# A change to a kernel

A Trainium2 kernel in Tile. Each change is traced through the code before it is run; then its result is given, and at the end why.

## The inputs

From the reference program:

~~~python
D_MODEL = 1024
BATCH = 1
SEQ = 512
DEPTH = 1
DEC_BATCH = 8
DEC_SEQ = 4
PAST_LEN = 1024
PAGE_SIZE = 128
A_HEADS = 8
A_HEAD_DIM = 64
A_WIDTH = A_HEADS * A_HEAD_DIM
B_HEADS = 4
B_KEY_DIM = 128
B_VAL_DIM = 128
B_KEY_WIDTH = B_HEADS * B_KEY_DIM
B_WIDTH = B_HEADS * B_VAL_DIM
MIX_WIDTH = A_WIDTH + B_WIDTH
PROJ_SPLITS = (A_WIDTH, A_WIDTH, A_WIDTH, B_KEY_WIDTH, B_KEY_WIDTH, B_WIDTH, B_WIDTH)
IN_WIDTH = 3 * A_WIDTH + 2 * B_KEY_WIDTH + 2 * B_WIDTH
MOBA_BLOCK = 256
MOBA_TOPK = 3
Q_CHUNK = 64
HG_CHUNK = 16
N_BUCKETS = 32
REL_MAX_DIST = 4096
D_FF = 2816
NORM_EPS = 1e-6
NEG_INF = -1e30
kernel_name = 'hymba_moba_hgrn2_macaron_step'
_drawn_inputs = setup_inputs
def setup_inputs(seed: int = 0) -> dict:
    key = jax.random.key(seed)
    ks = jax.random.split(key, 24)
    n_pages = PAST_LEN // PAGE_SIZE
    n_used = DEC_BATCH * n_pages
    n_phys = n_used + n_used // 4
    def nrm(k, shape, scale):
        return scale * jax.random.normal(k, shape, jnp.float32)
    def gain(k, shape):
        return 1.0 + 0.02 * jax.random.normal(k, shape, jnp.float32)
    page_table = jax.random.permutation(ks[5], n_phys)[:n_used].reshape(DEC_BATCH, n_pages).astype(jnp.int32)
    return {
        'x_prompt': nrm(ks[0], (BATCH, SEQ, D_MODEL), 1.0),
        'x_sample': nrm(ks[1], (DEC_BATCH, DEC_SEQ, D_MODEL), 1.0),
        'cache_k': nrm(ks[2], (DEPTH, n_phys, PAGE_SIZE, A_HEADS, A_HEAD_DIM), 1.0),
        'cache_v': nrm(ks[3], (DEPTH, n_phys, PAGE_SIZE, A_HEADS, A_HEAD_DIM), 1.0),
        'state_hgrn': nrm(ks[4], (DEPTH, DEC_BATCH, B_HEADS, B_KEY_DIM, B_VAL_DIM), 0.5),
        'page_table': page_table,
        'rel_bias_table': nrm(ks[6], (N_BUCKETS, A_HEADS), 0.5),
        'lb_logits': nrm(ks[7], (DEPTH + 1, B_KEY_WIDTH), 1.0),
        'ffn1_norm': gain(ks[8], (DEPTH, D_MODEL)),
        'ffn1_gate': nrm(ks[9], (DEPTH, D_MODEL, D_FF), D_MODEL ** -0.5),
        'ffn1_up': nrm(ks[10], (DEPTH, D_MODEL, D_FF), D_MODEL ** -0.5),
        'ffn1_down': nrm(ks[11], (DEPTH, D_FF, D_MODEL), D_FF ** -0.5),
        'mix_norm': gain(ks[12], (DEPTH, D_MODEL)),
        'w_in': nrm(ks[13], (DEPTH, D_MODEL, IN_WIDTH), D_MODEL ** -0.5),
        'q_norm': gain(ks[14], (DEPTH, A_HEAD_DIM)),
        'k_norm': gain(ks[15], (DEPTH, A_HEAD_DIM)),
        'hgrn_out_norm': gain(ks[16], (DEPTH, B_WIDTH)),
        'w_out': nrm(ks[17], (DEPTH, MIX_WIDTH, D_MODEL), MIX_WIDTH ** -0.5),
        'ffn2_norm': gain(ks[18], (DEPTH, D_MODEL)),
        'ffn2_gate': nrm(ks[19], (DEPTH, D_MODEL, D_FF), D_MODEL ** -0.5),
        'ffn2_up': nrm(ks[20], (DEPTH, D_MODEL, D_FF), D_MODEL ** -0.5),
        'ffn2_down': nrm(ks[21], (DEPTH, D_FF, D_MODEL), D_FF ** -0.5),
    }
def setup_inputs(seed=0):
    import zlib
    import numpy as np
    out = dict(_drawn_inputs(seed))
    spreads = {}
    factors = {'ffn1_norm': 6.325,
     'q_norm': 200.0,
     'k_norm': 26.833,
     'hgrn_out_norm': 159.987,
     'ffn2_norm': 26.22,
     'rel_bias_table': 57.36,
     'cache_k': 3.148,
     'cache_v': 3.152}
    for name, (base, spread) in spreads.items():
        noise = np.random.default_rng([zlib.crc32(name.encode()), seed]).standard_normal(out[name].shape)
        drawn = base * np.exp(spread * noise) if base else spread * noise
        out[name] = __import__('jax').numpy.asarray(drawn.astype(out[name].dtype))
    for name, factor in factors.items():
        out[name] = (out[name] * factor).astype(out[name].dtype)
    return out
~~~

## The kernel

This version passes the check below. Parts that the changes do not touch are left out, as marked.

~~~python
from contextlib import ExitStack
import numpy as np
import concourse.bacc as bacc
import concourse.bass as bass
import concourse.tile as tile
from concourse import mybir
from concourse.bass_utils import run_bass_kernel_spmd
F32 = mybir.dt.float32
F32R = mybir.dt.float32r
I32 = mybir.dt.int32
U8 = mybir.dt.uint8
AF = mybir.ActivationFunctionType
ALU = mybir.AluOpType
AX = mybir.AxisListType
PSUM = bass.MemoryType.PSUM
DRAM = bass.MemoryType.DRAM
D = 1024
KD = D // 128
SEQ = 512
DB = 8
DS = 4
NS = DB * DS
T = SEQ + NS
HT = T // 2
FF = 2816
NFF = FF // 128
FGROUPS = ((0, 8), (8, 8), (16, 6))
AW = 512
HEADS = 8
HD = 64
BH = 4
PAST = 1024
PAGE = 128
NPHYS = 80
EPS = 1e-6
NEG = -1e30
SCALE = HD ** -0.5
COLS = {"qa": 0, "ka": 512, "va": 1024, "qb": 1536, "fb": 2048, "ib": 2560, "gb": 3072}
BUCKET_STARTS = (16, 23, 32, 46, 64, 91, 128, 182, 256, 363, 512, 725, 1024)
RLEN = 1155
RTOP = 1027
RWIN = 639
MAGIC = 1597463007.0
NZ = 4
OVER = 0.0027
MANUAL = True
PRIO = {"head": 4, "prompt": 1, "rest": 2, "score": 0}
IN_ORDER = [(n, int(j)) for n, j in (x.split(":") for x in (
# ... lines 49 to 78 left out
class Engine:
    BASE = {"dve": 0.07, "act": 0.1, "pool": 0.15}
    ELEM = {"dve": 1.04e-3, "act": 0.83e-3, "pool": 2.0e-3}
    def __init__(self, order, part, real):
        self.order, self.part, self.real = order, part, real
    @staticmethod
    def tensors(args, kw):
        for x in list(args) + list(kw.values()):
            t = getattr(x, "tensor", x)
            if hasattr(t, "name") and hasattr(x, "shape"):
                yield t.name
    @staticmethod
    def free(ap):
        n = 1
        for d in ap.shape[1:]:
            n *= d
        return n
    def __getattr__(self, op):
        real = getattr(self.real, op)
        def call(*args, **kw):
            r = real(*args, **kw)
            names = list(self.tensors(args, kw))
            if op == "dma_start":
                self.order.dma(self.part, 4 * args[1].shape[0] * self.free(args[1]), names)
            elif op == "indirect_dma_start":
                self.order.dma(self.part, 4 * args[0].shape[0] * self.free(args[0]),
                               names + [args[3].ap.tensor.name], 1.0)
            else:
                self.order.spend(self.part, self.cost(op, args, kw), names, op)
            return r
# ... lines 109 to 124 left out
class Order:
    def __init__(self):
        self.free = dict.fromkeys(("pe", "dve", "act", "pool", "sp", "dma"), 0.0)
        self.written, self.touched, self.slots = {}, {}, {}
        self.t = 0.0
        self.count = 0
        self.chains = []
    def arrival(self, tile):
        self.t = max(self.t, self.written.get(tile.tensor.name, 0.0))
    def born(self, pool, tag, bufs, name):
        q = self.slots.setdefault((id(pool), tag), [])
        if len(q) == bufs:
            old = q.pop(0)
            self.written[name] = self.touched[name] = self.touched.get(old, 0.0)
        q.append(name)
    def start(self, part, names):
        s = self.free[part]
        for i, n in enumerate(names):
            t = self.touched.get(n, 0.0) if i == 0 else self.written.get(n, 0.0)
            s = max(s, t + 0.1)
        return s
# ... lines 146 to 163 left out
    def dma(self, part, size, names, cost=0.06):
        s = self.start(part, names)
        self.free[part] = s + cost
        e = max(self.free["dma"], s + cost + 1.5) + size / 330e3
        self.free["dma"] = e
        for n in names:
            self.touched[n] = max(e, self.touched.get(n, 0.0))
        self.written[names[0]] = e + 0.3
    def spawn(self, gen, prio=0):
        self.count += 1
        c = {"gen": gen, "ready": self.t, "prio": prio, "wait": None, "n": self.count}
        self.chains.append(c)
    def step(self, c):
        self.t = c["ready"]
        try:
            c["wait"] = next(c["gen"])
        except StopIteration:
            self.chains.remove(c)
        c["ready"] = self.t
    def run(self, backbone):
        wait, done = None, False
        def able(c):
            return c["wait"] is None or c["wait"]()
        while not done or self.chains:
            now = self.free["pe"]
            ready = [c for c in self.chains if able(c)]
            due = [c for c in ready if c["ready"] <= now]
            if due:
                self.step(min(due, key=lambda c: (c["prio"], c["n"])))
            elif not done and (wait is None or wait()):
                self.t = 0.0
                try:
                    wait = next(backbone)
                except StopIteration:
                    done = True
            else:
                assert ready, "every chain waits for another"
                c = min(ready, key=lambda c: c["ready"])
                self.free["pe"] = max(now, c["ready"])
                self.step(c)
class Core:
    def __init__(self, nc, order):
        self.tensor = Engine(order, "pe", nc.tensor)
        self.vector = Engine(order, "dve", nc.vector)
        self.scalar = Engine(order, "act", nc.scalar)
        self.gpsimd = Engine(order, "pool", nc.gpsimd)
        self.sync = Engine(order, "sp", nc.sync)
        self.allow_non_contiguous_dma = nc.allow_non_contiguous_dma
class Build:
    def __init__(self, tc, a, o, ctx):
        self.tc, self.a, self.o, self.ctx = tc, a, o, ctx
        self.order = Order()
        self.nc = Core(tc.nc, self.order)
        self.n = 0
    def tl(self, pool, shape, tag, dt=F32, bufs=1):
        self.n += 1
        t = pool.tile(list(shape), dt, name=f"{tag}_{self.n}", tag=tag, bufs=bufs)
        self.order.born(pool, tag, bufs, t.name)
        return t
    def mm2(self):
        return self.tl(self.ps, [128, 2, 512], "mm", bufs=2)
    def sm(self):
        return self.tl(self.ps, [128, 512], "sm", bufs=4)
    @staticmethod
    def halves(x):
        return x.rearrange("p (h t) -> p h t", h=2)
    @staticmethod
    def tiles(x):
        return x.rearrange("p (i c) -> p i c", i=4)
    def weight_blocks(self):
        a, out = self.a, []
        def block(m, r0, nk, c0):
            out.append((m[r0:r0 + 128 * nk, c0:c0 + 128], nk))
        def ffn(p):
            for g0, ng in FGROUPS:
                for f in range(g0, g0 + ng):
                    block(a[p + "_gate"][0], 0, KD, 128 * f)
                    block(a[p + "_up"][0], 0, KD, 128 * f)
                for m in range(KD):
                    block(a[p + "_down"][0], 128 * g0, ng, 128 * m)
        ffn("ffn1")
        for n, j in IN_ORDER:
            block(a["w_in"][0], 0, KD, COLS[n] + 128 * j)
        for m in range(KD):
            block(a["w_out"][0], 0, KD, 128 * m)
        ffn("ffn2")
        return out
    def w_dma(self):
        if self.w_loaded < len(self.blocks):
            src, nk = self.blocks[self.w_loaded]
            raw = self.tl(self.wp, [128, 8, 128], "raw", bufs=2)
            self.nc.sync.dma_start(raw[:, :nk], src.rearrange("(k p) m -> p k m", p=128))
            self.w_raw.append((raw, nk))
            self.w_loaded += 1
    def w_split(self):
        if self.w_raw:
            nc = self.nc
            raw, nk = self.w_raw.pop(0)
            hi = self.tl(self.wp, [128, 8, 128], "whi", F32R, bufs=2)
            lo = self.tl(self.wp, [128, 8, 128], "wlo", F32R, bufs=2)
            nc.scalar.copy(hi[:, :nk], raw[:, :nk])
            nc.vector.tensor_tensor(lo[:, :nk], raw[:, :nk], hi[:, :nk].bitcast(F32), op=ALU.subtract)
            self.w_ready.append((hi, lo))
    def weights_start(self):
        self.blocks = self.weight_blocks()
        self.w_loaded, self.w_raw, self.w_ready = 0, [], []
        self.w_dma()
        self.w_dma()
    def next_w(self, ahead=True):
        if not self.w_ready:
            self.w_split()
            self.w_dma()
        w = self.w_ready.pop(0)
        if ahead:
            self.w_split()
            self.w_dma()
        return w
    def gemm_unit(self, ps, w, k, x, first, last):
        nc = self.nc
        (hi, lo), (xh, xl) = w, x
        for i, (ww, xx) in enumerate(((hi, xh), (hi, xl), (lo, xh))):
            for h in range(2):
                nc.tensor.matmul(ps[:, h, :HT], ww[:, k], xx[:, h * HT:(h + 1) * HT],
                                 start=first and i == 0, stop=last and i == 2)
    def gemm(self, ps, x, nk, order=None):
        w = self.next_w()
        ks = order or range(nk)
        for n, k in enumerate(ks):
            self.gemm_unit(ps, w, k, x[k], n == 0, n == nk - 1)
            yield
    def split_x(self, src, k, scale, pool=None):
        nc = self.nc
        hi = self.tl(pool or self.xp, [128, T], f"xh{k}", F32R)
        lo = self.tl(pool or self.xp, [128, T], f"xl{k}", F32R)
        if scale is None:
            nc.scalar.copy(hi, src)
            nc.vector.tensor_tensor(lo, src, hi.bitcast(F32), op=ALU.subtract)
        else:
            nc.scalar.activation(hi, src, AF.Identity, scale=scale)
            nc.vector.scalar_tensor_tensor(lo, src, scale, hi.bitcast(F32), op0=ALU.mult, op1=ALU.subtract)
        return hi, lo
    def rsqrt(self, src, scale, n, tag):
        nc = self.nc
        v = self.tl(self.sp, [128, n], "v_" + tag)
        nc.vector.tensor_scalar(v, src, scale, EPS, op0=ALU.mult, op1=ALU.add)
        yi = self.tl(self.sp, [128, n], "y_" + tag, I32, bufs=2)
        t = self.tl(self.sp, [128, n], "t_" + tag)
        nc.vector.tensor_scalar(yi, v.bitcast(I32), 1, None, op0=ALU.logical_shift_right)
        nc.vector.tensor_scalar(yi, yi, -1.0, MAGIC, op0=ALU.mult, op1=ALU.add)
        y = yi.bitcast(F32)
        for _ in range(3):
            nc.vector.tensor_tensor(t, y, y, op=ALU.mult)
            nc.vector.scalar_tensor_tensor(t, t, -0.5, v, op0=ALU.mult, op1=ALU.mult)
            nc.vector.scalar_tensor_tensor(y, t, 1.5, y, op0=ALU.add, op1=ALU.mult)
        return y
    TOK0 = (0, 128, 256, 384, T - 128)
    def norm_add(self, m, x):
        nc = self.nc
        if m == 0:
            self.sq = self.tl(self.sp, [128, T], "sqsum")
            nc.scalar.activation(self.sq, x, AF.Square)
        else:
            s = self.tl(self.sp, [128, T], "sq1", bufs=2)
            nc.scalar.activation(s, x, AF.Square)
            nc.gpsimd.tensor_tensor(self.sq, self.sq, s, op=ALU.add)
    def norm(self):
        nc = self.nc
        self.R = None
        yield
        pa, pb = self.sm(), self.sm()
        for i, t0 in enumerate(self.TOK0):
            p = pa[:, 128 * i:128 * i + 128] if i < 4 else pb[:, :128]
            nc.tensor.matmul(p, self.sq[:, t0:t0 + 128], self.ones, start=True, stop=True)
        v = self.tl(self.sp, [128, 5], "nv")
        nc.vector.tensor_copy(v[:, :4], self.tiles(pa)[:, :, 0])
        nc.vector.tensor_copy(v[:, 4:], pb[:, :1])
        r = self.rsqrt(v, 1.0 / D, 5, "n")
        yield
        pa, pb = self.sm(), self.sm()
        for i in range(5):
            p = pa[:, 128 * i:128 * i + 128] if i < 4 else pb[:, :128]
            nc.tensor.matmul(p, r[:, i:i + 1].to_broadcast([128, 128]), self.ident, start=True, stop=True)
        R = self.tl(self.sp, [128, T], "R")
        nc.vector.tensor_copy(R[:, :SEQ], pa)
        nc.scalar.copy(R[:, SEQ:], pb[:, 96:128])
        self.R = R
    def have_R(self):
        return self.R is not None
    def ffn(self, pool, x, xg, done, first=None):
        nc = self.nc
        for g0, ng in FGROUPS:
            hs = []
            for f in range(g0, g0 + ng):
                if f == 0 and first:
                    pg = self.tl(pool, [128, T], "t_g", bufs=2)
                    pu = self.tl(pool, [128, T], "t_u")
                    for d, p in ((pg, first[0]), (pu, first[1])):
                        nc.scalar.copy(self.halves(d), p[:, :, :HT])
                    pg, pu = self.halves(pg), self.halves(pu)
                else:
                    pg = self.mm2()
                    yield from self.gemm(pg, xg, KD)
                yield self.have_R
                t = self.tl(pool, [128, T], "t_g", bufs=2)
                nc.vector.tensor_tensor(self.halves(t), pg[:, :, :HT], self.halves(self.R), op=ALU.mult)
                s = self.tl(pool, [128, T], "t_s", bufs=2)
                nc.scalar.activation(s, t, AF.Silu)
                nc.vector.tensor_tensor(s, s, self.R, op=ALU.mult)
                if f or not first:
                    pu = self.mm2()
                    yield from self.gemm(pu, xg, KD)
                h = self.tl(pool, [128, T], "t_h", bufs=2)
                nc.vector.tensor_tensor(self.halves(h), pu[:, :, :HT], self.halves(s), op=ALU.mult)
                hi = self.tl(pool, [128, T], f"hh{f - g0}", F32R)
                lo = self.tl(pool, [128, T], f"hl{f - g0}", F32R)
                nc.scalar.copy(hi, h)
                nc.vector.tensor_tensor(lo, h, hi.bitcast(F32), op=ALU.subtract)
                hs.append((hi, lo))
            for m in range(KD):
                pd = self.mm2()
                yield from self.gemm(pd, hs, ng)
                nc.vector.scalar_tensor_tensor(self.halves(x[m]), pd[:, :, :HT], 0.5, self.halves(x[m]),
                                               op0=ALU.mult, op1=ALU.add)
                if g0 + ng == NFF:
                    done(m)
    def setup(self):
        nc, a, ctx, tc = self.nc, self.a, self.ctx, self.tc
        self.cp = ctx.enter_context(tc.tile_pool(name="const", bufs=1))
        self.sp = ctx.enter_context(tc.tile_pool(name="small", bufs=1))
        self.wp = ctx.enter_context(tc.tile_pool(name="weights", bufs=1))
        self.xp = ctx.enter_context(tc.tile_pool(name="xg", bufs=1))
        self.ps = ctx.enter_context(tc.tile_pool(name="psum", bufs=1, space=PSUM))
        self.dp = ctx.enter_context(tc.tile_pool(name="scratch", bufs=1, space=DRAM))
        fc = self.cp.tile([128, 142], F32, name="fc")
        nc.sync.dma_start(fc, a["fconst"])
        self.ident = fc[:, :128]
        self.bones = fc[:, 128:130]
        self.iota4 = fc[:, 130:134]
        self.bmask = fc[:32, 134:142]
        self.ones = self.cp.tile([128, 128], F32, name="ones")
        nc.vector.memset(self.ones, 1.0)
        self.gains = self.cp.tile([128, 3, KD], F32, name="gains")
    def small(self, rp):
        nc, a = self.nc, self.a
        loads = []
        def load(dst, src):
            loads.append((dst, src))
        self.lm = self.cp.tile([128, 7, 64], U8, name="lm")
        self.lmi = rp.tile([128, 7, 64], I32, name="lmi")
        load(self.lmi, a["lmask"].rearrange("p (l c) -> p l c", l=7))
        self.qkg = self.cp.tile([128, 2], F32, name="qkg")
        for i, n in enumerate(("k_norm", "q_norm")):
            for h in range(2):
                load(self.qkg[64 * h:64 * h + 64, i:i + 1], a[n].rearrange("l d -> d l"))
        self.gkrow = self.cp.tile([128, 2, HD], F32, name="gkrow")
# ... lines 419 to 421 left out
        self.hgain = self.cp.tile([128, BH], F32, name="hgain")
        load(self.hgain, a["hgrn_out_norm"].rearrange("l (h v) -> v (l h)", h=BH))
        self.lbl = self.cp.tile([128, 2, BH], F32, name="lbl")
        for i in range(2):
            load(self.lbl[:, i], a["lb_logits"][i].rearrange("(h k) -> k h", h=BH))
        self.pt = self.cp.tile([128, DB], I32, name="pt")
# ... lines 428 to 431 left out
        self.ic = self.cp.tile([128, 5], I32, name="ic")
        load(self.ic, a["iconst"])
        self.tab = rp.tile([33, HEADS], F32, name="tab")
        nc.gpsimd.memset(self.tab[32:33], NEG)
        load(self.tab[:32], a["rel_bias_table"])
        self.oh = rp.tile([33, RLEN], F32, name="oh")
        load(self.oh, a["onehot"])
        self.rs = rp.tile([HEADS, RLEN], F32, name="rsb")
        for dst, src in loads:
# ... lines 441 to 447 left out
    def small_setup(self):
# ... lines 449 to 451 left out
        mx = self.cp.tile([128, BH], F32, name="lbmax")
        nc.vector.tensor_tensor(mx, lbl[:, 0], lbl[:, 1], op=ALU.max)
        for i in range(2):
            nc.vector.tensor_tensor(lbl[:, i], lbl[:, i], mx, op=ALU.subtract)
        nc.scalar.activation(lbl, lbl, AF.Exp)
        nc.vector.tensor_tensor(mx, lbl[:, 0], lbl[:, 1], op=ALU.add)
        nc.vector.reciprocal(mx, mx)
        fs = self.cp.tile([128, 3, BH], F32, name="fscale")
        nc.vector.scalar_tensor_tensor(fs[:, 0], lbl[:, 1], 0.5, mx, op0=ALU.mult, op1=ALU.mult)
        nc.vector.tensor_scalar(fs[:, 1], fs[:, 0], -1.0, 1.0, op0=ALU.mult, op1=ALU.add)
        nc.vector.tensor_scalar(fs[:, 2], fs[:, 0], -1.0, None, op0=ALU.mult)
        self.fs = fs
        self.idx = self.cp.tile([128, DB, 4], I32, name="idx")
        for q in range(4):
            nc.vector.scalar_tensor_tensor(self.idx[:, :, q], self.pt, 64.0,
                                           self.ic[:, q:q + 1].to_broadcast([128, DB]), op0=ALU.mult, op1=ALU.add)
        for c0 in range(0, RLEN, 512):
            n = min(512, RLEN - c0)
            p = self.sm()
            nc.tensor.matmul(p[:HEADS, :n], self.tab, self.oh[:, c0:c0 + n], start=True, stop=True)
            nc.vector.tensor_copy(self.rs[:, c0:c0 + n], p[:HEADS, :n])
        rd = self.dp.tile([HEADS, RLEN], F32, name="rbias")
        nc.sync.dma_start(rd, self.rs)
        self.rp = self.dp.tile([HEADS, 128, RWIN], F32, name="rprompt")
        nc.sync.dma_start(self.rp, bass.AP(tensor=rd.tensor, offset=rd.offset + RLEN - RWIN,
                                           ap=[[RLEN, HEADS], [0, 128], [1, RWIN]]))
        self.rq = self.dp.tile([HEADS, DS, RLEN], F32, name="rsample")
        nc.sync.dma_start(self.rq, bass.AP(tensor=rd.tensor, offset=rd.offset,
                                           ap=[[RLEN, HEADS], [0, DS], [1, RLEN]]))
    def load_x(self, p, x):
        nc, a = self.nc, self.a
        gr = p.tile([3 * KD, 128], F32, name="grow")
        for i, n in enumerate(("ffn1_norm", "mix_norm", "ffn2_norm")):
            nc.scalar.dma_start(gr[KD * i:KD * i + KD], a[n].rearrange("l (k p) -> (l k) p", p=128))
        s = p.tile([NS, D], F32, name="xins")
        nc.scalar.dma_start(s, a["x_sample"].rearrange("b t d -> (b t) d"))
        xin = p.tile([128, 4, D], F32, name="xin")
        src = a["x_prompt"][0].rearrange("(i p) d -> p i d", p=128)
        for c in range(0, D, 256):
            nc.sync.dma_start(xin[:, :, c:c + 256], src[:, :, c:c + 256])
            if c == 0:
                self.weights_start()
        g = self.sm()
        nc.tensor.transpose(g[:, :3 * KD], gr, self.ident[:3 * KD, :3 * KD])
        nc.vector.tensor_copy(self.gains.rearrange("p a k -> p (a k)"), g[:, :3 * KD])
        pss = self.sm()
        for k in range(KD):
            nc.tensor.transpose(pss[:, NS * k:NS * k + NS], s[:, 128 * k:128 * k + 128], self.ident[:NS, :NS])
        for k in range(KD):
            nc.scalar.copy(x[k][:, SEQ:], pss[:, NS * k:NS * k + NS])
        xg = []
        self.w_split()
        self.w_split()
        first = [(self.mm2(), self.w_ready.pop(0)) for _ in range(2)]
        def product(k):
            for ps, w in first:
                self.gemm_unit(ps, w, k, xg[k], k == 0, k == KD - 1)
        for k in range(KD):
            ps = self.sm()
            for i in range(4):
                nc.tensor.transpose(ps[:, 128 * i:128 * i + 128], xin[:, i, 128 * k:128 * k + 128], self.ident)
            if k % 2:
                nc.vector.tensor_copy(x[k][:, :SEQ], ps)
            else:
                nc.scalar.copy(x[k][:, :SEQ], ps)
            xg.append(self.split_x(x[k], k, self.gains[:, 0, k:k + 1]))
            self.norm_add(k, x[k])
            if k:
                product(k - 1)
        product(KD - 1)
        self.w_dma()
        self.w_dma()
        return xg, [ps for ps, _ in first]
    def ffn1(self, xspill):
        nc = self.nc
        with self.tc.tile_pool(name="ffn1", bufs=1) as pool, self.tc.tile_pool(name="relb", bufs=1) as rp:
            x = [pool.tile([128, T], F32, name=f"x{k}") for k in range(KD)]
            with self.tc.tile_pool(name="xin", bufs=1) as p:
                xg, first = self.load_x(p, x)
            self.order.spawn(self.norm())
            self.R = None
            self.order.spawn(self.small(rp))
            out = []
            def done(m):
                out.append(self.split_x(x[m], m, self.gains[:, 1, m:m + 1]))
                self.norm_add(m, x[m])
                nc.sync.dma_start(xspill[m], x[m])
            yield from self.ffn(pool, x, xg, done, first)
        self.R = None
        self.order.spawn(self.norm())
        self.xg = out
    def project(self, pool, tag, scale=None, bufs=1):
        nc = self.nc
        ps = self.mm2()
        yield from self.gemm(ps, self.xg, KD)
        yield self.have_R
        z = self.tl(pool, [128, T], tag, bufs=bufs)
        if scale is None:
            nc.vector.tensor_tensor(self.halves(z), ps[:, :, :HT], self.halves(self.R), op=ALU.mult)
        else:
            nc.vector.scalar_tensor_tensor(self.halves(z), ps[:, :, :HT], scale, self.halves(self.R),
                                           op0=ALU.mult, op1=ALU.mult)
        return z
    def to_tokens(self, z, dst, dst_s, eng=None):
        nc = self.nc
        ps, p2 = self.sm(), self.sm()
        for i in range(4):
            nc.tensor.transpose(ps[:, 128 * i:128 * i + 128], z[:, 128 * i:128 * i + 128], self.ident)
        nc.tensor.transpose(p2[:NS, :128], z[:, SEQ:], self.ident)
        nc.scalar.copy(dst, self.tiles(ps))
        nc.vector.tensor_copy(dst_s, p2[:NS, :128])
    def pair_qk(self, j, zk, zq):
        nc, mp = self.nc, self.mp
# ... lines 565 to 615 left out
    def pair_v(self, j, z):
        nc, mp = self.nc, self.mp
        yield
        vt = self.tl(mp, [128, 4, 128], "vt", bufs=2)
        self.to_tokens(z, vt, self.vs[:, 128 * j:128 * j + 128])
        nc.sync.dma_start(self.o["v_prompt"][0, 0].rearrange("(i p) h d -> p i (h d)", p=128)
                          [:, :, 128 * j:128 * j + 128], vt)
        self.vts[j] = vt
        self.nv += 1
        self.z_free += 1
        if self.nv == 4:
            nc.sync.dma_start(self.o["v_sample"][0].rearrange("b t h d -> (b t) (h d)"), self.vs)
    def bias_load(self, j):
        for hh in range(2):
            B = self.tl(self.mp, [128, 512], f"bias{hh}", bufs=self.NBIAS)
            self.nc.sync.dma_start(B, bass.AP(tensor=self.rp.tensor,
                                              offset=self.rp.offset + (2 * j + hh) * 128 * RWIN + 127,
                                              ap=[[RWIN - 1, 128], [1, 512]]))
            self.bias[2 * j + hh] = B
    def prompt_tile(self, j, i):
        nc, mp = self.nc, self.mp
# ... lines 637 to 641 left out
        for hh in range(2):
# ... lines 643 to 655 left out
        for hh in range(2):
# ... lines 657 to 674 left out
    def prompt_pair(self, j):
        yield lambda: self.nqk > j and self.nv > j and self.done_prompt >= j
        for i in range(4):
            self.order.spawn(self.prompt_tile(j, i), PRIO["prompt"])
        yield lambda: self.ntile[j] == 4
        if j + self.NBIAS < 4:
            self.bias_load(j + self.NBIAS)
        self.done_prompt += 1
    def sample_setup(self):
        nc, mp = self.nc, self.mp
        self.KS = mp.tile([128, 4, NS], F32, name="KS")
        self.QB = mp.tile([128, DB * 32 + 24], F32, name="QB")
        nc.gpsimd.memset(self.QB, 0.0)
        self.vs = mp.tile([NS, 512], F32, name="vs")
        self.AS = mp.tile([128, 4, NS], F32, name="AS")
        sb = mp.tile([128, PAST + DS], F32, name="sbias")
# ... lines 691 to 700 left out
        self.sbias = sb
    def gather(self, src, b, q, tag, bufs):
        t = self.tl(self.mp, [128, 1024], tag, bufs=bufs)
        rows = src[0].rearrange("n (r s) h d -> (n r) (s h d)", s=2)
        self.nc.gpsimd.indirect_dma_start(t, None, rows,
                                          bass.IndirectOffsetOnAxis(ap=self.idx[:, b, q:q + 1], axis=0))
        return t.rearrange("p (s c) -> p s c", s=2)
    def load_k(self, b, q):
        self.kq[b, q] = self.gather(self.a["cache_k"], b, q, "K", self.NK)
    def load_v(self, b, q):
        self.vq[b, q] = self.gather(self.a["cache_v"], b, q, "V", self.NV)
    @staticmethod
    def ahead(b, q, n):
        x = 4 * b + q + n
        return (x // 4, x % 4) if x < 4 * DB else None
    def sample_scores(self, b):
        nc, mp = self.nc, self.mp
        SC = self.tl(mp, [128, PAST + NS], "SC", bufs=2)
        G = self.tl(mp, [128, 5, 4], "G", bufs=2)
        for q in range(4):
            K = self.kq.pop((b, q))
            self.order.arrival(K)
            yield
            KT = self.tl(mp, [128, 4, 2, 128], "KT", bufs=self.NKT)
# ... lines 725 to 737 left out
            S = self.sm()[:, :256]
# ... lines 739 to 752 left out
    def sample_rest(self, b):
        nc, mp = self.nc, self.mp
        SC, G = self.scored.pop(b)
# ... lines 756 to 764 left out
        blocks = SC[:, :PAST].rearrange("p (i n q) -> p n i q", i=8, n=4)
# ... lines 766 to 774 left out
        PT = self.tl(mp, [128, 8 * 32 + 24], "PT")
        nc.gpsimd.memset(PT[:, 256:], 0.0)
        PO = self.tl(mp, [NS, 32 + 24], "PO")
# ... lines 778 to 785 left out
        ps = self.sm()
# ... lines 787 to 795 left out
        for q in range(4):
# ... lines 797 to 799 left out
            V = self.vq.pop((b, q))
# ... lines 801 to 816 left out
        for hh in range(2):
# ... lines 818 to 821 left out
    def first_gathers(self):
        yield lambda: self.nqk >= 3
        for i in range(self.NK):
            self.load_k(i // 4, i % 4)
        yield lambda: self.nqk == 4
        for i in range(self.NV):
            self.load_v(i // 4, i % 4)
    def samples_scores(self):
        yield lambda: self.nqk == 4
        for b in range(DB):
            if b >= 2:
                yield lambda b=b: self.soft_done >= b - 1
            yield from self.sample_scores(b)
            yield
    def samples_rest(self):
        for b in range(DB):
            yield lambda b=b: b in self.scored and self.nv == 4
            yield from self.sample_rest(b)
            yield
    def hgrn_head(self, h, zf, zq, zi):
        nc, mp, a = self.nc, self.mp, self.a
# ... lines 843 to 853 left out
        V = self.tl(mp, [128, 4, 128], "hV")
# ... lines 855 to 860 left out
        def lr(x, n, w):
            v = x[:, :n].rearrange("p (m two w) -> p m two w", two=2, w=w)
            return v[:, :, 0], v[:, :, 1]
        def prepare(lv):
            w = 1 << lv
            n = T if lv < 2 else SEQ
            if lv == 0:
                KH = k
            else:
                KH = self.tl(mp, [128, T], "hkh", bufs=2)
# ... lines 871 to 874 left out
            QH = self.tl(mp, [128, T // 2], "hqh", bufs=2)
# ... lines 876 to 883 left out
        at = self.tl(mp, [128, 4, 128], "at")
# ... lines 885 to 892 left out
        ps, p2 = self.sm(), self.sm()
# ... lines 894 to 901 left out
        for lv in range(9):
            w = 1 << lv
            KH, QH = hold
# ... lines 905 to 959 left out
        sq = self.tl(self.sp, [128, T], "sq1", bufs=2)
# ... lines 961 to 974 left out
        ps = self.sm()
# ... lines 976 to 980 left out
        for g in range(2):
# ... lines 982 to 987 left out
            if g == 0:
# ... lines 989 to 996 left out
                if h in self.rec_set:
                    nc.vector.scalar_tensor_tensor(rec[:, :SEQ], p1, gn, rec[:, :SEQ], op0=ALU.mult, op1=ALU.mult)
                    nc.vector.scalar_tensor_tensor(rs, x, gn, rs, op0=ALU.mult, op1=ALU.mult)
                else:
                    nc.scalar.activation(rec[:, :SEQ], p1, AF.Identity, scale=gn)
                    nc.vector.tensor_scalar(rs, x, gn, None, op0=ALU.mult)
                self.rec_set.add(h)
                self.recd.add(h)
            ps = self.sm()
            nc.tensor.matmul(ps, kts, vm.rearrange("p b v -> p (b v)"), start=True, stop=True)
            nc.vector.tensor_tensor(s, s, ps.rearrange("p (b v) -> p b v", b=4), op=ALU.add)
            nc.sync.dma_start(self.o["state_sample"][0, 4 * g:4 * g + 4, h].rearrange("b k v -> k b v"), s)
        self.heads_done = h + 1
    def gate(self, j, z):
        nc = self.nc
        first = j not in self.rec_set
        t = self.rec[j] if first else self.tl(self.sp, [128, T], "sq1", bufs=2)
        nc.scalar.activation(t, z, AF.Tanh)
        nc.vector.scalar_tensor_tensor(t, t, 1.0, z, op0=ALU.add, op1=ALU.mult)
        if not first:
            nc.vector.tensor_tensor(self.rec[j], self.rec[j], t, op=ALU.mult)
        self.rec_set.add(j)
        self.gated.add(j)
    def heads(self):
        for h in range(BH):
            yield lambda h=h: h in self.zs
            yield from self.hgrn_head(h, *self.zs.pop(h))
            yield
    def split_mixed(self, parts):
        nc = self.nc
        for ready, k in parts:
            yield ready
            if k < 4:
                nc.vector.tensor_copy(self.attn[k][:, SEQ:], self.AS[:, k])
            self.mixed[k] = self.split_x(self.attn[k] if k < 4 else self.rec[k - 4], k, None)
    NBIAS, NK, NV, NKT = 1, 3, 3, 1
    def mix(self):
        nc = self.nc
        with self.tc.tile_pool(name="mix", bufs=1) as mp:
            self.mp = mp
            self.attn = [mp.tile([128, T], F32, name=f"attn{j}") for j in range(4)]
            self.rec = [mp.tile([128, T], F32, name=f"rec{j}") for j in range(4)]
            self.pair, self.vts, self.bias, self.kq, self.vq = {}, {}, {}, {}, {}
            self.scored, self.zs = {}, {}
            self.ntile = [0] * 4
# ... lines 1042 to 1056 left out
            for n, j in IN_ORDER:
                if n == "gb":
                    yield lambda: self.z_used - self.z_free < NZ
                    z = yield from self.project(mp, "z", 0.5, bufs=NZ)
                    self.z_used += 1
                    self.z_free += 1
                    self.gate(j, z)
                    continue
                if n in ("ka", "va"):
                    yield lambda j=j: j < 2 or self.done_prompt >= j - 1
                if n != "gb":
                    yield lambda: self.z_used - self.z_free < NZ
                z = yield from self.project(mp, "z", 0.5 if n in ("fb", "qb") else None, bufs=NZ)
                self.z_used += 1
                zp[n, j] = z
# ... lines 1072 to 1075 left out
                elif n == "ib":
                    self.zs[j] = (zp["fb", j], zp["qb", j], z)
            self.mixed = {}
            parts = [(lambda h=h: h in self.gated and h in self.recd, 4 + h) for h in range(3)]
            parts += [(lambda: self.rest_done == DB and self.done_prompt == 4, j) for j in range(4)]
            parts += [(lambda: 3 in self.gated and 3 in self.recd, 7)]
            self.order.spawn(self.split_mixed(parts), 1)
            self.wo = [(m, self.mm2(), self.next_w(m == 0)) for m in range(2)]
            LAG = 3
            for n in range(KD + LAG):
                for m, ps, w in self.wo:
                    i = n - LAG * m
                    if 0 <= i < KD:
                        k = parts[i][1]
                        yield lambda i=i: len(self.mixed) > i
                        self.gemm_unit(ps, w, k, self.mixed[k], i == 0, i == KD - 1)
                        yield
                if n == KD - 1:
                    self.w_split()
                    self.w_dma()
            yield lambda: self.heads_done == BH
            self.mix_order = [k for _, k in parts]
    def ffn2(self, xspill):
        nc = self.nc
        with self.tc.tile_pool(name="ffn2", bufs=1) as pool:
            x = [pool.tile([128, T], F32, name=f"y{k}") for k in range(KD)]
            for k in range(KD):
                nc.sync.dma_start(x[k], xspill[k])
            xg = []
            for m in range(KD):
                if m < 2:
                    ps = self.wo[m][1]
                else:
                    ps = self.mm2()
                    yield from self.gemm(ps, self.mixed, KD, self.mix_order)
                nc.vector.tensor_tensor(self.halves(x[m]), ps[:, :, :HT], self.halves(x[m]), op=ALU.add)
                xg.append(self.split_x(x[m], m, self.gains[:, 2, m:m + 1], pool))
                self.norm_add(m, x[m])
            self.R = None
            self.order.spawn(self.norm())
            out = self.o["y_prompt"][0].rearrange("(i p) d -> p i d", p=128)
            out_s = self.o["y_sample"].rearrange("b t d -> (b t) d")
            def store(m):
                yield
                y = self.tl(pool, [128, 4, 128], "yt", bufs=2)
                ys = self.tl(pool, [NS, 128], "ys", bufs=2)
                self.to_tokens(x[m], y, ys)
                nc.sync.dma_start(out[:, :, 128 * m:128 * m + 128], y)
                nc.sync.dma_start(out_s[:, 128 * m:128 * m + 128], ys)
                self.stored += 1
            self.stored = 0
            yield from self.ffn(pool, x, xg, lambda m: self.order.spawn(store(m)))
            yield lambda: self.stored == KD
    def run(self):
        self.setup()
        xspill = [self.dp.tile([128, T], F32, name=f"xs{k}") for k in range(KD)]
        def backbone():
            yield from self.ffn1(xspill)
            yield from self.mix()
            yield from self.ffn2(xspill)
        if MANUAL:
            with self.tc.manual_schedule():
                self.order.run(backbone())
        else:
            self.order.run(backbone())
OUTPUTS = {
    "y_prompt": (1, SEQ, D), "y_sample": (DB, DS, D),
    "k_prompt": (1, 1, SEQ, HEADS, HD), "v_prompt": (1, 1, SEQ, HEADS, HD),
    "state_prompt": (1, 1, BH, 128, 128),
# ... lines 1145 to 1147 left out
def kernel(**inputs):
# ... lines 1149 to 1152 left out
    a = {n: nc.dram_tensor(n, list(v.shape), mybir.dt.from_np(v.dtype), kind="ExternalInput").ap()
         for n, v in arrays.items()}
    o = {n: nc.dram_tensor(n, list(s), F32, kind="ExternalOutput").ap() for n, s in OUTPUTS.items()}
# ... lines 1156 to 1161 left out
~~~

## The check

Each version is built for the chip and then run in the instruction-level simulator with its race detector on. The run must end, and the outputs must be finite and agree with the reference within bounds. A version can fail by a data race, a semaphore race, a deadlock, NaN or inf, wrong values, a read of memory that it has not written, or a refusal by the build. The simulator fills memory that was never written with NaN and refuses most reads of bytes that still belong to an earlier tile. Tile gives a tile its slot at its first write; tiles of one tag take their slots in the order in which the code first writes them, while other ready work may be reordered; a deadlock over slots is found when the kernel is built.

## Change 1, to the kernel above

~~~diff
--- before.py
+++ after.py
@@ -1,4 +1,4 @@
-from contextlib import ExitStack
+from contextlib import ExitStack, contextmanager
 import numpy as np
 import concourse.bacc as bacc
 import concourse.bass as bass
@@ -214,16 +214,28 @@
         self.tc, self.a, self.o, self.ctx = tc, a, o, ctx
         self.order = Order()
         self.nc = Core(tc.nc, self.order)
-        self.n = 0
+        self.n = self.nmm = self.nsm = 0
+        self.px_kind = None
     def tl(self, pool, shape, tag, dt=F32, bufs=1):
         self.n += 1
         t = pool.tile(list(shape), dt, name=f"{tag}_{self.n}", tag=tag, bufs=bufs)
         self.order.born(pool, tag, bufs, t.name)
         return t
     def mm2(self):
-        return self.tl(self.ps, [128, 2, 512], "mm", bufs=2)
+        self.nmm += 1
+        pool = self.px if self.px_kind == "mm" and self.nmm % 2 else self.ps
+        return self.tl(pool, [128, 2, 512], "mm")
     def sm(self):
+        self.nsm += 1
+        if self.px_kind == "sm" and self.nsm % 3 == 0:
+            return self.tl(self.px, [128, 512], "sm", bufs=2)
         return self.tl(self.ps, [128, 512], "sm", bufs=4)
+    @contextmanager
+    def psum_rest(self, kind):
+        with self.tc.tile_pool(name="psum_" + kind, bufs=1, space=PSUM) as self.px:
+            self.px_kind = kind
+            yield
+            self.px_kind = None
     @staticmethod
     def halves(x):
         return x.rearrange("p (h t) -> p h t", h=2)
@@ -264,11 +276,21 @@
             nc.scalar.copy(hi[:, :nk], raw[:, :nk])
             nc.vector.tensor_tensor(lo[:, :nk], raw[:, :nk], hi[:, :nk].bitcast(F32), op=ALU.subtract)
             self.w_ready.append((hi, lo))
-    def weights_start(self):
-        self.blocks = self.weight_blocks()
-        self.w_loaded, self.w_raw, self.w_ready = 0, [], []
-        self.w_dma()
-        self.w_dma()
+    def first_weights(self):
+        nc = self.nc
+        src, nk = self.blocks[self.w_loaded]
+        self.w_loaded += 1
+        raw = self.tl(self.wp, [128, 8, 128], "raw", bufs=2)
+        hi = self.tl(self.wp, [128, 8, 128], "whi", F32R, bufs=2)
+        lo = self.tl(self.wp, [128, 8, 128], "wlo", F32R, bufs=2)
+        parts = [slice(i, i + nk // 2) for i in (0, nk // 2)]
+        def load(i):
+            nc.sync.dma_start(raw[:, parts[i]], src.rearrange("(k p) m -> p k m", p=128)[:, parts[i]])
+        def split(i):
+            k = parts[i]
+            nc.scalar.copy(hi[:, k], raw[:, k])
+            nc.vector.tensor_tensor(lo[:, k], raw[:, k], hi[:, k].bitcast(F32), op=ALU.subtract)
+        return (hi, lo), load, split
     def next_w(self, ahead=True):
         if not self.w_ready:
             self.w_split()
@@ -325,7 +347,7 @@
         else:
             s = self.tl(self.sp, [128, T], "sq1", bufs=2)
             nc.scalar.activation(s, x, AF.Square)
-            nc.gpsimd.tensor_tensor(self.sq, self.sq, s, op=ALU.add)
+            (nc.vector if m == KD - 1 else nc.gpsimd).tensor_tensor(self.sq, self.sq, s, op=ALU.add)
     def norm(self):
         nc = self.nc
         self.R = None
@@ -349,36 +371,49 @@
         self.R = R
     def have_R(self):
         return self.R is not None
+    def hidden(self, pool, i, pg):
+        nc = self.nc
+        t = self.tl(pool, [128, T], "t_g", bufs=2)
+        nc.vector.tensor_tensor(self.halves(t), pg[:, :, :HT], self.halves(self.R), op=ALU.mult)
+        s = self.tl(pool, [128, T], "t_s", bufs=2)
+        nc.scalar.activation(s, t, AF.Silu)
+        nc.vector.tensor_tensor(s, s, self.R, op=ALU.mult)
+        def then(pu):
+            h = self.tl(pool, [128, T], "t_h", bufs=2)
+            nc.vector.tensor_tensor(self.halves(h), pu[:, :, :HT], self.halves(s), op=ALU.mult)
+            hi = self.tl(pool, [128, T], f"hh{i}", F32R)
+            lo = self.tl(pool, [128, T], f"hl{i}", F32R)
+            nc.scalar.copy(hi, h)
+            nc.vector.tensor_tensor(lo, h, hi.bitcast(F32), op=ALU.subtract)
+            return hi, lo
+        return then
     def ffn(self, pool, x, xg, done, first=None):
         nc = self.nc
         for g0, ng in FGROUPS:
             hs = []
+            late = []
             for f in range(g0, g0 + ng):
                 if f == 0 and first:
-                    pg = self.tl(pool, [128, T], "t_g", bufs=2)
-                    pu = self.tl(pool, [128, T], "t_u")
-                    for d, p in ((pg, first[0]), (pu, first[1])):
+                    for tag, p in zip(("t_s", "t_h"), first):
+                        d = self.tl(pool, [128, T], tag, bufs=2)
                         nc.scalar.copy(self.halves(d), p[:, :, :HT])
-                    pg, pu = self.halves(pg), self.halves(pu)
-                else:
-                    pg = self.mm2()
-                    yield from self.gemm(pg, xg, KD)
-                yield self.have_R
-                t = self.tl(pool, [128, T], "t_g", bufs=2)
-                nc.vector.tensor_tensor(self.halves(t), pg[:, :, :HT], self.halves(self.R), op=ALU.mult)
-                s = self.tl(pool, [128, T], "t_s", bufs=2)
-                nc.scalar.activation(s, t, AF.Silu)
-                nc.vector.tensor_tensor(s, s, self.R, op=ALU.mult)
-                if f or not first:
+                        late.append(self.halves(d))
+                    continue
+                pg = self.mm2()
+                yield from self.gemm(pg, xg, KD)
+                if late or self.R is None:
                     pu = self.mm2()
                     yield from self.gemm(pu, xg, KD)
-                h = self.tl(pool, [128, T], "t_h", bufs=2)
-                nc.vector.tensor_tensor(self.halves(h), pu[:, :, :HT], self.halves(s), op=ALU.mult)
-                hi = self.tl(pool, [128, T], f"hh{f - g0}", F32R)
-                lo = self.tl(pool, [128, T], f"hl{f - g0}", F32R)
-                nc.scalar.copy(hi, h)
-                nc.vector.tensor_tensor(lo, h, hi.bitcast(F32), op=ALU.subtract)
-                hs.append((hi, lo))
+                    yield self.have_R
+                    if late:
+                        hs.append(self.hidden(pool, 0, late[0])(late[1]))
+                        late = []
+                    hs.append(self.hidden(pool, f - g0, pg)(pu))
+                    continue
+                then = self.hidden(pool, f - g0, pg)
+                pu = self.mm2()
+                yield from self.gemm(pu, xg, KD)
+                hs.append(then(pu))
             for m in range(KD):
                 pd = self.mm2()
                 yield from self.gemm(pd, hs, ng)
@@ -487,44 +522,77 @@
         nc.scalar.dma_start(s, a["x_sample"].rearrange("b t d -> (b t) d"))
         xin = p.tile([128, 4, D], F32, name="xin")
         src = a["x_prompt"][0].rearrange("(i p) d -> p i d", p=128)
-        for c in range(0, D, 256):
-            nc.sync.dma_start(xin[:, :, c:c + 256], src[:, :, c:c + 256])
-            if c == 0:
-                self.weights_start()
+        def load(c, n):
+            nc.sync.dma_start(xin[:, :, c:c + n], src[:, :, c:c + n])
+        self.blocks = self.weight_blocks()
+        self.w_loaded, self.w_raw, self.w_ready = 0, [], []
+        w = [self.first_weights() for _ in range(2)]
+        load(0, 128)
+        w[0][1](0)
+        load(128, 128)
+        w[0][1](1)
+        w[1][1](0)
+        load(256, 256)
+        w[1][1](1)
+        load(512, 256)
+        load(768, 256)
         g = self.sm()
         nc.tensor.transpose(g[:, :3 * KD], gr, self.ident[:3 * KD, :3 * KD])
         nc.vector.tensor_copy(self.gains.rearrange("p a k -> p (a k)"), g[:, :3 * KD])
+        turned, xg = {}, []
+        def turn(k):
+            if k < KD:
+                turned[k] = ps = self.sm()
+                for i in range(4):
+                    nc.tensor.transpose(ps[:, 128 * i:128 * i + 128], xin[:, i, 128 * k:128 * k + 128], self.ident)
+        def take(k):
+            if k % 2:
+                nc.vector.tensor_copy(x[k][:, :SEQ], turned[k])
+            else:
+                nc.scalar.copy(x[k][:, :SEQ], turned[k])
+            xg.append(self.split_x(x[k], k, self.gains[:, 0, k:k + 1]))
+        turn(0)
         pss = self.sm()
         for k in range(KD):
             nc.tensor.transpose(pss[:, NS * k:NS * k + NS], s[:, 128 * k:128 * k + 128], self.ident[:NS, :NS])
+        xs = p.tile([128, KD, NS], F32, name="xs")
+        nc.vector.tensor_copy(xs, pss[:, :KD * NS].rearrange("p (k t) -> p k t", k=KD))
         for k in range(KD):
-            nc.scalar.copy(x[k][:, SEQ:], pss[:, NS * k:NS * k + NS])
-        xg = []
+            nc.gpsimd.tensor_copy(x[k][:, SEQ:], xs[:, k])
+        turn(1)
+        w[0][2](0)
+        take(0)
+        ps = [self.mm2(), self.mm2()]
+        LAG = 3
+        for n in range(KD + LAG):
+            turn(n + 2)
+            if n == 1:
+                w[0][2](1)
+            if n + 1 < KD:
+                take(n + 1)
+            if n == 1:
+                w[1][2](0)
+            if n == 2:
+                w[1][2](1)
+            if n < KD:
+                self.norm_add(n, x[n])
+            for m in range(2):
+                k = n - LAG * m
+                if 0 <= k < KD:
+                    self.gemm_unit(ps[m], w[m][0], k, xg[k], k == 0, k == KD - 1)
+                if n == 4 and m == 0:
+                    self.w_dma()
+                    self.w_dma()
+                if n == KD - 1 and m == 0:
+                    self.w_split()
         self.w_split()
-        self.w_split()
-        first = [(self.mm2(), self.w_ready.pop(0)) for _ in range(2)]
-        def product(k):
-            for ps, w in first:
-                self.gemm_unit(ps, w, k, xg[k], k == 0, k == KD - 1)
-        for k in range(KD):
-            ps = self.sm()
-            for i in range(4):
-                nc.tensor.transpose(ps[:, 128 * i:128 * i + 128], xin[:, i, 128 * k:128 * k + 128], self.ident)
-            if k % 2:
-                nc.vector.tensor_copy(x[k][:, :SEQ], ps)
-            else:
-                nc.scalar.copy(x[k][:, :SEQ], ps)
-            xg.append(self.split_x(x[k], k, self.gains[:, 0, k:k + 1]))
-            self.norm_add(k, x[k])
-            if k:
-                product(k - 1)
-        product(KD - 1)
         self.w_dma()
         self.w_dma()
-        return xg, [ps for ps, _ in first]
+        return xg, ps
     def ffn1(self, xspill):
         nc = self.nc
-        with self.tc.tile_pool(name="ffn1", bufs=1) as pool, self.tc.tile_pool(name="relb", bufs=1) as rp:
+        with self.tc.tile_pool(name="ffn1", bufs=1) as pool, self.tc.tile_pool(name="relb", bufs=1) as rp, \
+                self.psum_rest("mm"):
             x = [pool.tile([128, T], F32, name=f"x{k}") for k in range(KD)]
             with self.tc.tile_pool(name="xin", bufs=1) as p:
                 xg, first = self.load_x(p, x)
@@ -1032,7 +1100,7 @@
     NBIAS, NK, NV, NKT = 1, 3, 3, 1
     def mix(self):
         nc = self.nc
-        with self.tc.tile_pool(name="mix", bufs=1) as mp:
+        with self.tc.tile_pool(name="mix", bufs=1) as mp, self.psum_rest("sm"):
             self.mp = mp
             self.attn = [mp.tile([128, T], F32, name=f"attn{j}") for j in range(4)]
             self.rec = [mp.tile([128, T], F32, name=f"rec{j}") for j in range(4)]
@@ -1080,31 +1148,24 @@
             parts += [(lambda: self.rest_done == DB and self.done_prompt == 4, j) for j in range(4)]
             parts += [(lambda: 3 in self.gated and 3 in self.recd, 7)]
             self.order.spawn(self.split_mixed(parts), 1)
-            self.wo = [(m, self.mm2(), self.next_w(m == 0)) for m in range(2)]
-            LAG = 3
-            for n in range(KD + LAG):
-                for m, ps, w in self.wo:
-                    i = n - LAG * m
-                    if 0 <= i < KD:
-                        k = parts[i][1]
-                        yield lambda i=i: len(self.mixed) > i
-                        self.gemm_unit(ps, w, k, self.mixed[k], i == 0, i == KD - 1)
-                        yield
-                if n == KD - 1:
-                    self.w_split()
-                    self.w_dma()
+            self.wo = self.mm2()
+            w = self.next_w()
+            for i, (_, k) in enumerate(parts):
+                yield lambda i=i: len(self.mixed) > i
+                self.gemm_unit(self.wo, w, k, self.mixed[k], i == 0, i == KD - 1)
+                yield
             yield lambda: self.heads_done == BH
             self.mix_order = [k for _, k in parts]
     def ffn2(self, xspill):
         nc = self.nc
-        with self.tc.tile_pool(name="ffn2", bufs=1) as pool:
+        with self.tc.tile_pool(name="ffn2", bufs=1) as pool, self.psum_rest("mm"):
             x = [pool.tile([128, T], F32, name=f"y{k}") for k in range(KD)]
             for k in range(KD):
-                nc.sync.dma_start(x[k], xspill[k])
+                nc.gpsimd.dma_start(x[k], xspill[k])
             xg = []
             for m in range(KD):
-                if m < 2:
-                    ps = self.wo[m][1]
+                if m == 0:
+                    ps = self.wo
                 else:
                     ps = self.mm2()
                     yield from self.gemm(ps, self.mixed, KD, self.mix_order)
~~~

### Trace

1. The diff, hunk by hunk.
- Import: `contextmanager`.
- `mm2`/`sm`/`psum_rest`: tag `mm` in `ps` drops to one buffer; pool `px` gives a second `mm` or two more `sm`.
- `first_weights`: replaces `weights_start`; tags `raw`, `whi`, `wlo`, loaded and split in halves.
- `norm_add`: the last add moves to VectorE.
- `hidden`/`ffn`: the first products are parked in `t_s` and `t_h`, with a `late` path.
- `load_x`: new load order, `turn`, `take`, tile `xs`, LAG 3, new places for `w_dma` and `w_split`.
- `ffn1`, `mix`, `ffn2`: `psum_rest` added.
- `mix` tail: one early `wo`; `ffn2` loads `xspill` from GpSimd and treats only m == 0 specially.

2. PSUM space. One [128,2,512] fp32 tile is 4 KiB per partition, two banks. `ps` holds 2 + 4 = 6 banks. `px` adds 2 for "mm", or 2 × 1 for "sm". The total is 8, which the Trainium skill's PSUM page gives as the bank count. It fits.

3. Can `mm2` need three tiles at once? With kind "mm", odd `nmm` takes `px` and even takes `ps`. Calls 1 and 2 are the two products of `load_x`; both are copied out by `nc.scalar.copy(self.halves(d), p[:, :, :HT])` before calls 3 and 4 (f=1). After f=1, `hidden` reads both before call 5. Counts: ffn1 makes 2 + 42 + 24 = 68, mix makes 28 + 1, so `wo` is call 97 in `ps`. In ffn2, m=1 is call 98, also in `ps`, behind the residual add that reads `wo`. No call waits for its own later reader.

4. `sm` rotation in `load_x` (four slots): g, turn0, pss, turn1, turn2 (g's slot, already copied), turn3 (turn0's, `take(0)` written), turn4 (pss's, copied to `xs`), turn5 (turn1's, taken at n=0). Turn7 at n=5 takes turn3's slot, taken at n=2. In mix every third call goes to two `px` slots and the others to four, so each slot returns after six calls rather than four. That is looser than before.

5. Operands. `nc.gpsimd.tensor_copy(x[k][:, SEQ:], xs[:, k])` reads SBUF: the PSUM bank was first copied by VectorE. The last `norm_add` runs VectorE on SBUF. The ffn2 loads from GpSimd are plain fp32 DMAs. All are legal.

6. Are the halves of the first weights written before use? nk = 8, parts 0:4 and 4:8. Product 0 uses k=0 at n=0 after `w[0][2](0)`, and k=4 at n=4 after `w[0][2](1)` at n=1. Product 1 uses k=0 at n=3 after its half 0 at n=1, and k=4 at n=7 after half 1 at n=2. Each byte has a writer ahead of its reader. In each product only k=0, i=0 carries `start`, and the two products use separate banks.

7. `late` path: f=0 parks gate in `t_s` and up in `t_h`. `hidden(pool, 0, late[0])` takes a second `t_s`, then a second `t_h`. The next `hidden` asks for a third `t_s`, whose slot holds `late[0]`, read already. The third `t_h` replaces `late[1]`, also read. Two buffers suffice.

8. Weight slots, `whi`/`wlo` with `bufs=2`. hi1 and hi2 come from `first_weights`. At n=4 two `w_dma` calls load raw3 and raw4. At n=7, after product 0's last unit, `w_split` writes hi3 into hi1's slot. After the loop `w_split` writes hi4 into hi2's slot, behind product 1's last unit at n=10. Both are sound. Then raw5 and raw6 are loaded. `w_ready` now holds [hi3, hi4].

9. What does the first `next_w` in `ffn` do? `w_ready` is not empty, so `w = self.w_ready.pop(0)` gives hi3. With `ahead` true, `self.w_split()` requests hi5 and writes `nc.scalar.copy(hi[:, :nk], raw[:, :nk])`. The two slots hold hi3 and hi4, neither read by any matmul yet. The `gemm_unit` calls that read hi3 are written after this copy. Before the change both ready entries were popped in `load_x`, so `next_w` found `w_ready` empty: it split one, popped it and split one ahead, two live tiles. Now three are wanted.

10. Does the excess drain? Each call pops one and splits one: entry 2, after pop 1, after split 2. `w_dma` keeps `w_raw` at 2. So for up f=1, hi6 wants hi4's slot before hi4 is read, and so on through ffn1 and mix. The excess stays until the block list ends.

11. Is that only a stall? hi5's copy on ScalarE must await all hi3 readers, the 48 matmuls of gate f=1. The subtraction for lo5 on VectorE reads hi5, so VectorE stops too. `run` uses `manual_schedule()`, so the written order is the intended order; if slots are granted strictly in it, hi5 can never get one. If instead only each engine keeps its order, TensorE can finish gate f=1 unless something in that stretch needs ScalarE or VectorE.

12. Does something need them? The chains are interleaved between gemm units. `norm` sends matmuls of `self.sq`, then VectorE copies and `rsqrt` behind lo5, then matmuls reading `r`. If those last ones land before gate f=1 ends, the cycle is: r matmul → VectorE → lo5 → hi5 copy → last gate matmul → behind the r matmul. The model may place them later, in up f=1, where that cycle does not close. `Order.born` gives hi5 the time of hi3's past touches only, so the planner does not see the wait.

13. Later stretches. In mix the same excess spans 28 projections with head, prompt and sample chains between units. For example `to_tokens` needs PSUM slots freed by ScalarE and VectorE copies queued behind a blocked split, while TensorE must pass those transposes to finish the gemm. `sm` has six slots, so many requests inside one projection meet this. Under `manual_schedule()` ScalarE and VectorE keep their written order, so a blocked split holds all that follows. Bodies of several chains are left out; the slot excess in `next_w` does not rest on them.

14. Other places, briefly. The mix tail removes the second early `wo`, and `next_w()` there splits ahead with the same excess. At `psum_rest("sm")` exit, `heads_done == BH` and all of `mixed` are awaited, so `px` tiles are finished. Reusing banks across pools leaves ordering to tile releases.

15. Forecast. The leading fault is in `load_x`: the second `w_split` now leaves two ready splits unconsumed, and `next_w` asks for a third from two slots before issuing the reader that frees one. Under strict order this blocks at the first gemm; under per-engine order it closes through the interleaved chains. The expected failure is a slot deadlock, with a small chance that the schedule slips past every cycle.

Verdict before the run: it deadlocks (chance of passing: 10 in 100).

### Result

The version deadlocked.

~~~text
DeadlockException: Deadlock detected!
Tile whi_467_4384 (needed by I-4386, InstTensorCopy from kernel.py::99) is waiting for a slot of tag 'whi' of pool 'weights' (bufs=2); all of that tag's slots are held by whi_450_4241, whi_457_4293.
Tile raw_469_4388 (needed by I-4389, InstDMACopy from kernel.py::99) is waiting for a slot of tag 'raw' of pool 'weights' (bufs=2); all of that tag's slots are held by raw_452_4245, raw_459_4297.
If the tiles on a line above must be live at the same time, raise bufs= for their tag or give some of them another tag.
  line 1217, in kernel: with tile.TileContext(nc) as tc, ExitStack() as ctx:
~~~

## Trying a fix

Steps 8 to 10 found it: two ready splits after `load_x`. `whi_467_4384` is the third, with `whi_450_4241` and `whi_457_4293` holding both slots; `raw_469_4388` waits behind it. A repair must leave one ready split and two raws, so the trailing split and one load go.

~~~diff
--- before.py
+++ after.py
@@ -586,6 +586,4 @@
                 if n == KD - 1 and m == 0:
                     self.w_split()
-        self.w_split()
-        self.w_dma()
         self.w_dma()
         return xg, ps
~~~

After `load_x` one split is ready and two raws are loaded. Each `next_w` pops the ready split and puts the next one into the slot of a weight whose matmuls are all already written, so two buffers suffice through ffn1, mix and ffn2. Keeping both loads would have made three raws for two slots. The remaining risk is a later fault in mix or ffn2, such as the single `mm` buffer meeting left-out chains; that seems unlikely. Chance of passing: 85 in 100.

The patched version passed the check.

The run confirms that `load_x` may hand over one ready split; the patched version was not run on a chip. It cures the fault and gives up one split and one load made ahead. "A repair must leave one ready split and two raws" is too strong: `next_w` could instead split only when `w_ready` is empty and load only while `w_raw` is shorter than two. No hunk was tested alone.

## Why change 1 failed

With `bufs=2` a tag has room for one popped and one ready split. A third, requested before the popped tile's readers are written, waits for those readers and holds up what follows it on ScalarE and VectorE. The build deadlocks once those readers, directly or through an engine's order, wait in turn for the held work. The message's advice to raise `bufs=` is for tiles that must be live at the same time, which these three need not be. Before the change, `load_x` popped both ready blocks, so `next_w` kept two live.

On a chip. The build stops while the instructions are being ordered, so no program exists and nothing reaches a chip.

The trace in hindsight. The forecast was right, and steps 9 and 10 decided it. One count is false: step 11 calls all 48 matmuls of gate f=1 readers of hi3, but in `gemm_unit` two of every three products read `hi`, so 32 read hi3 and the other 16 read lo3. The argument does not rest on that count.

The result settles step 11's doubt: a block under strict written order would name a tile of the first gemm, while the tile named comes much later, by its number likely where mix begins. The excess therefore stalls without a deadlock until some later work, likely a chain's, closes a cycle. Step 12's kind of `norm` cycle is likely, there rather than at gate f=1, but the message does not name it. Step 13's `to_tokens` example was a guess at interleaving and leaned on left-out bodies. The further site in step 14, the `next_w()` of the mix tail, has the same cause; in the patched version it inherits no excess.

To carry over. When a change alters how many prefetched tiles wait at a handover, count popped, ready and newly requested tiles at the next consumer against `bufs`, before the popped tile's readers are written. Where there is an excess, look for anything ahead of those readers, in this product or, if the excess repeats, in a later one, that needs work queued behind the blocked copy.
